# A change to a kernel

A Trainium2 kernel in raw Bass. Each change is traced through the code before it is run; then its result is given, and at the end why.

## The inputs

From the reference program:

~~~python
D_MODEL = 2048
BATCH = 1
SEQ = 256
DEPTH = 2
MIX = D_MODEL
D_MLA = MIX // 2
D_CONV = MIX - D_MLA
N_HEADS = 8
NOPE_DIM = 128
ROPE_DIM = 64
V_DIM = D_MLA // N_HEADS
QK_DIM = NOPE_DIM + ROPE_DIM
Q_LORA = 512
KV_LORA = 256
ROPE_THETA = 10000.0
Q_BLOCK = 128
CONV_K = 31
IN_COLS = Q_LORA + KV_LORA + ROPE_DIM + D_MLA + 2 * D_CONV + D_CONV
EPS = 1e-6
DEPTH_2 = 1
GRID_W = 64
D_MIX = D_MODEL
NH_A = 4
DH_A = D_MIX // 2 // NH_A
W_A = NH_A * DH_A
NH_B = 8
DH_B = (D_MIX - W_A) // NH_B
W_B = NH_B * DH_B
CHUNK = 64
WIN_ROWS_MAX = 8
WIN_COLS = 16
D_FF = ((8 * D_MODEL // 3 + 255) // 256) * 256
CONV_W = 3
N_MOD = 6
N_GATES = 4 * NH_A
IN_SIZES = (W_A, W_A, W_A, W_A, N_GATES, W_B, W_B, W_B)
IN_COLS_2 = sum(IN_SIZES)
IN_SPLITS = tuple(int(s) for s in np.cumsum(IN_SIZES)[:-1])
_drawn_inputs = setup_inputs
def setup_inputs(seed=0):
    out = dict(first_inputs(seed))
    for name, value in second_inputs(seed + 1).items():
        if name != "x":
            out[name + "_2"] = value
    return out
def setup_inputs(seed=0):
    import zlib
    import numpy as np
    out = dict(_drawn_inputs(seed))
    spreads = {}
    factors = {'ada_b': 2.794,
     'q_lat_g': 8.0,
     'kv_lat_g': 3.987,
     'q_norm_g': 8.0,
     'k_norm_g': 8.0,
     'glu_b': 8.0,
     'dw_b': 5.653,
     'conv_ln_g': 3.042,
     'conv_ln_b': 8.0,
     'b_pw': 5.612,
     'g_norm1_2': 8.0,
     'g_head_a_2': 45.2,
     'rpb_2': 8.0,
     'g_norm2_2': 8.0,
     'conv_b_2': 23.698,
     'g_final_2': 8.595}
    for name, (base, spread) in spreads.items():
        noise = np.random.default_rng([zlib.crc32(name.encode()), seed]).standard_normal(out[name].shape)
        drawn = base * np.exp(spread * noise) if base else spread * noise
        out[name] = __import__('jax').numpy.asarray(drawn.astype(out[name].dtype))
    for name, factor in factors.items():
        out[name] = (out[name] * factor).astype(out[name].dtype)
    return out
~~~

## The kernel

This version passes the check below. Parts that the changes do not touch are left out, as marked.

~~~python
from contextlib import ExitStack
import math
import concourse.bass as bass
from concourse import mybir
F32 = mybir.dt.float32
F32R = mybir.dt.float32r
I32 = mybir.dt.int32
ALU = mybir.AluOpType
ACT = mybir.ActivationFunctionType
AX_X = mybir.AxisListType.X
P = 128
T = 256
TT = T // P
DM = 2048
KT = DM // P
# ... lines 16 to 21 left out
CT = DC // P
# ... lines 23 to 35 left out
GROUP = 2048
AC = 1024
CB2 = GROUP // AC
AU = DM * CB2 // P
AC_T = AC // P
ASLOTS = 4
FSLOTS = 8
PAD = 2 * GRID - 1
HEADS_AHEAD = 4
MLSTM_FIRST = 3
MEAN_STEPS = (2, 8, 13)
LAST_MEAN_STEP = 1
# ... lines 48 to 54 stand in the diff
UP_FIRST = 8
HALF_STEPS = 8
ROPE_THETA = 10000.0
ROUND = 1.5 * 2.0 ** 23
PI_IN = 3.1415925
TWO_PI = (6.28125, 1.93500518798828125e-3, 3.01991598195675e-7)
class Product:
    def __init__(self, name, weights, blocks, cols, units, body, kind, hi, lo, col, ada=None, early=False):
# ... lines 63 to 72 left out
def program(nc, a, out):
    ctx = ExitStack()
    base = -(-nc.sbuf_base // 32) * 32
    with ctx:
        def at(name, kb, shape, dt=F32):
            return nc.alloc_sbuf_tensor_at(name, shape, dt, offset=base + int(kb * 1024))
# ... lines 79 to 85 left out
        xT = at("xT", 64, [P, KT, T])
        h_hi = at("h_hi", 80, [P, KT, T], F32R)
        h_lo = at("h_lo", 96, [P, KT, T], F32R)
        q_tok = at("q_tok", 80, [P, TT, NH, QK])
        k_tok = at("k_tok", 92, [P, TT, NH, QK])
        v_tok = at("v_tok", 104, [P, TT, DC])
        k_sq = at("k_sq", 80, [P, TT * NH, QK])
        probT = at("probT", 96, [P, 2, TT, T])
# ... lines 94 to 105 stand in the diff
        ss = at("ss", 118 + 448 / 1024, [P, 2, TT * NH])
        inv_freq = at("inv_freq", 118 + 576 / 1024, [P, HALF])
        pos_i = at("pos_i", 118 + 704 / 1024, [P, TT], I32)
        pos_f = at("pos_f", 118 + 736 / 1024, [P, TT])
# ... lines 110 to 119 stand in the diff
        causal = at("causal", W0 + 24, [P, TT, T])
        g_qk = at("g_qk", W0 + 26, [P, LAYERS, 2, QK])
        dwT = at("dwT", W0 + 29, [P, LAYERS, CT, TAPS])
        cosT = at("cosT", W0 + 31, [P, TT, HALF])
        sinT = at("sinT", W0 + 31.25, [P, TT, HALF])
        krope = at("krope", W0 + 31.5, [P, TT, ROPE])
        W1 = W0 + 32
        mixsrc = at("mixsrc", W1, [P, KT, T])
        gate, cgate = mixsrc[:, 0:CT, :], mixsrc[:, CT:KT, :]
        scr = at("scr", W1, [P, KT, T])
        x_tok = at("x_tok", W1, [P, TT, DM])
        sq12 = at("sq12", W1 + 16, [P, 3, 2, T])
        sq3 = at("sq3", W0 + 28, [P, 3, 2, T])
        sq4 = at("sq4", 80, [P, 3, 2, T])
        sq_of = {1: sq12, 2: sq12, 3: sq3, 4: sq4}
        kropeT = at("kropeT", W1 + 8, [ROPE, T])
        UW = TAPS - 1 + T
        u_pad = at("u_pad", W1 + 16, [P, CT, UW])
# ... lines 138 to 143 stand in the diff
        h_full = at("h_full", W2 + 8, [P, KT, T])
        dw_rows = at("dw_rows", W2, [TAPS, LAYERS, DC])
        qnT = at("qnT", W2, [P, NH, T])
        knT = at("knT", W2 + 8, [P, NH, T])
        qrT = at("qrT", W2 + 16, [P, NH, T])
        krT = at("krT", W2 + 24, [P, NH, T])
        q_sq = at("q_sq", W2, [P, TT * NH, QK])
        ln_sq = at("ln_sq", W2 + 12, [P, CT, T])
# ... lines 152 to 154 left out
        B1 = W0 + 28
        lower = at("lower", W0 + 26, [P, TT, T])
        scr2 = at("scr2", B1, [P, KT, T])
        qaT = at("qaT", B1, [P, CT, T])
        qbT = at("qbT", B1 + 8, [P, NH, T])
        kbT = at("kbT", B1 + 16, [P, NH, T])
        vb_tok = at("vb_tok", B1 + 24, [P, TT, DC])
        bias = at("bias", B1 + 32, [P, 2, NH, ROWS, GRID])
        logit2 = at("logit2", B1 + 48, [P, HEADS_AHEAD, TT, T])
        probT2 = at("probT2", B1 + 56, [P, 2, TT, T])
        zrow = at("zrow", B1 + 60, [P, P])
# ... lines 166 to 172 stand in the diff
        hA_hi = at("hA_hi", B1 + 52, [P, CT, T], F32R)
        hA_lo = at("hA_lo", B1 + 16, [P, CT, T], F32R)
        g_T = at("g_T", 111, [4 * NHA, T])
        g_bias = at("g_bias", 80.25, [NHA, 4])
        i_row = at("i_row", 81, [NHA, 2, T])
        f_row = at("f_row", 83, [NHA, 2, T])
        l_row = at("l_row", 85, [NHA, 2, T])
        b_row = at("b_row", 87, [NHA, 2, T])
# ... lines 181 to 189 left out
        G_hi = at("G_hi", W0, [P, FT, T], F32R)
        G_lo = at("G_lo", W0 + 44, [P, FT, T], F32R)
        glu = at("glu", 116, [P, 2, T])
        y_tok = at("y_tok", W0 + 44, [P, TT, DM])
        fin = at("fin", W0, [P, KT, T])
        banks_g = [[bank(f"gemm{p}{q}") for q in range(2)] for p in range(2)]
        stat = bank("stat")
        bankS, bankT, bankO = bank("bankS"), bank("bankT"), bank("bankO")
        ring3 = [bankS, bankT, bankO]
# ... lines 199 to 205 left out
        ada_used = sem("ada_used")
        ada_zeroed = sem("ada_zeroed")
        halves_done = sem("halves_done")
# ... lines 209 to 217 left out
        stat_read = sem("stat_read")
# ... lines 219 to 224 left out
        gap_summed = sem("gap_summed")
# ... lines 226 to 232 left out
        conv_tap = sem("conv_tap")
# ... lines 234 to 276 left out
        full = [(k, UK) for k in range(0, KT, UK)]
# ... lines 278 to 334 left out
        after = {id(g): n for g, n in zip(prods, prods[1:] + [None])}
        PA, PB, PC = 236, 348, 476
        groups = []
        for n in range(12):
            if n < 6:
                groups.append((a["ada_w"][n // 3], n % 3, 118 * (n // 3) + 16 * (n % 3)))
            else:
# ... lines 342 to 348 stand in the diff
        uses += ["norm3", "mod11", "norm4"]
        USE = {n: i for i, n in enumerate(uses)}
        def stat_write(pe, use):
            if USE[use]:
                pe.wait_ge(stat_read, USE[use])
        def stat_wait(e, use):
            e.wait_ge(stat_ready, USE[use] + 1)
        X_TR, PAR_TR, KR_TR, QK_TR, Y_TR = 0, 8, [11, 28], [12, 29], 45
        par_sources = []
        for l in range(LAYERS):
            par_sources.append([a[n][l] for n in ("ada_b", "norm_g", "q_lat_g", "kv_lat_g", "glu_b", "dw_b",
                                                  "conv_ln_g", "conv_ln_b", "b_pw")])
        par_sources.append([a["b_ada_2"][0], a["g_norm1_2"][0]])
        par_sources.append([a["g_head_a_2"][0], a["g_norm2_2"][0], a["g_final_2"], a["conv_b_2"][0], a["conv_w_2"][0, 0]])
        par_sources.append([a["conv_w_2"][0, 1], a["conv_w_2"][0, 2]])
        n_const = sum(len(v) for v in par_sources) + 3 * LAYERS + 2
# ... lines 365 to 375 stand in the diff
        def none(i, k):
            pass
        def bodies(e, g, step):
            n = g.blocks // g.body
            if n > 1:
                with e.Fori(0, n) as i:
                    for k in range(g.body):
# ... lines 383 to 436 left out
        def ada_pieces(before, u, units):
# ... lines 438 to 443 left out
            return [(n, i * per + f, i * per + f, f, i * (per // ASLOTS) + ((AU * (n - 2) + f) // ASLOTS + 2 * AU // FSLOTS + 1))
# ... lines 445 to 447 left out
        def _(sp):
            def ada_load_first(n, j):
                slot = (AU * n + j) % FSLOTS
# ... lines 451 to 455 left out
            def load(g, i, k, before=None, _=None, __=None):
                if g is G["upa"] and before[0] is not g:
                    sp.wait_ge(hA_ready, NHA)
                for u, (k0, nk) in enumerate(g.units):
# ... lines 460 to 466 left out
                    for m, j, row, f, _ in ada_pieces(before, u, len(g.units)):
                        if before[0] is G["upa"]:
                            wait_full(sp, G["out2a"], 1, G["out2a"].body - 1)
                        sp.wait_ge(ada_used, j + (AU * m - ASLOTS + 1))
                        ada_load(m, row, f)
            for n in range(2):
                for j in range(AU):
                    if n or j >= FSLOTS:
                        sp.wait_ge(ada_used, AU * n + j - FSLOTS + 1)
# ... lines 476 to 486 left out
        def _(pool):
            steps = [0]
            def link(ins):
                steps[0] += 1
                ins.then_inc(pool_step, 1)
                pool.wait_ge(pool_step, steps[0])
            pool.memset(ident[:], 0.0).then_inc(ident_zero, 1)
            pool.wait_ge(ident_zero, 1)
# ... lines 495 to 501 stand in the diff
                ins = pool.affine_select(out=causal[:, t, :], in_=causal[:, t, :], compare_op=ALU.is_ge,
                                         fill=FAR, base=P * t, pattern=[[-1, T]], channel_multiplier=1)
            ins.then_inc(mask_done, 1)
            pool.wait_ge(mask_done, 1)
            for l in range(LAYERS):
                wait_out(pool, G["pw", l])
                link(pool.memset(qrT[ROPE:P], 0.0))
                pool.memset(krT[ROPE:P], 0.0).then_inc(rope_padded, 1)
# ... lines 510 to 516 stand in the diff
                ins = pool.affine_select(out=lower[:, t, :], in_=lower[:, t, :], compare_op=ALU.is_ge,
                                         fill=FAR, base=-P * t, pattern=[[1, T]], channel_multiplier=-1)
            ins.then_inc(mask_done, 1)
            nrow = NH * (2 * WIN_ROWS - 1)
            link(pool.memset(zrow[:], 0.0))
            pool.dma_start(rpb_pad, zrow[0:nrow, 0:PAD]).then_inc(pad_stored, 16)
            pool.wait_ge(pad_stored, 16)
            mid = GRID - WIN_COLS
# ... lines 525 to 543 left out
                                        base=(GRID - 1) + near - 1 - WIN_COLS,
                                        pattern=[[0, nv], [-1, outer]], channel_multiplier=-1)
                ins.then_inc(bias_masked, 1)
            wait_out(pool, G["mg"])
            link(pool.memset(sel[:], 0.0))
            link(pool.affine_select(out=sel[:], in_=sel[:], compare_op=ALU.not_equal, fill=1.0, base=0,
                                    pattern=[[-1, NHA], [0, P]], channel_multiplier=1))
            pool.dma_start(g_bias[:], a["b_gates_2"][0].rearrange("(k r) -> r k", r=NHA),
# ... lines 552 to 558 stand in the diff
            def link(ins):
                steps[0] += 1
                ins.then_inc(act_step, 1)
                act.wait_ge(act_step, steps[0])
            for n, v in enumerate((a["c"], a["c_2"])):
                act.dma_start(c_raw[:, n, :], v[0].rearrange("(k j) -> k j", j=AU).unsqueeze(1).to_broadcast(
                    [DM // AU, CB2, AU])).then_inc(c_loaded, 16)
            act.dma_start(x_tok[:], a["x"][0].rearrange("(t p) n -> p t n", p=P)).then_inc(x_loaded, 16)
            act.wait_ge(c_loaded, 32)
            act.activation(c_act[:], c_raw[:], ACT.Silu).then_inc(silu_done, 1)
# ... lines 569 to 621 left out
            def norm_root(r, buf):
                if r == 0:
                    act.wait_ge(tr_read, X_TR + 8)
                    for t in range(KT):
                        act.activation(buf[:, t, :], xT[:, t, :], ACT.Square).then_inc(sq_ready, 1)
                stat_wait(act, f"norm{r}")
                act.activation(rstd[:, 0, :], stat[:, 0:T], ACT.Sqrt, scale=1.0 / DM,
                               bias=eps_t[:]).then_inc(stat_read, 1)
            def norm(r, buf, shift):
                if r:
                    norm_root(r, buf)
                if shift is not None:
                    for t in range(KT):
                        act.wait_ge(t_ready, KT * r + t + 1)
                        act.activation(h_hi[:, t, :], buf[:, t, :], ACT.Identity,
                                       bias=mod[:, shift, t:t + 1]).then_inc(h_hi_ready, 1)
# ... lines 638 to 669 left out
            tr_copy(PAR_TR, par[:, 0:PB])
            tr_copy(PAR_TR + 1, par[:, PB:PB + 216])
# ... lines 672 to 676 left out
            for l in range(LAYERS):
                p0 = 118 * l
                norm(l, scr, 3 * l)
                g = G["lat", l]
                def full_copy(_, v, l=l):
                    if v < KT // 2:
                        for t in (2 * v, 2 * v + 1):
                            ins = act.activation(h_full[:, t, :], scr[:, t, :], ACT.Identity, bias=mod[:, 3 * l, t:t + 1])
                        if v == KT // 2 - 1:
# ... lines 686 to 690 left out
                def gate_of_u(i, k, g, l=l, p0=p0):
# ... lines 692 to 695 left out
                    for q in range(2):
                        ins = act.activation(sig[:, q, :], half(g, k, q), ACT.Sigmoid,
                                             bias=par[:, bass.ds(i * 2 + p0 + 78 + q + (4 if g is G["ub", l] else 0), 1)])
# ... lines 699 to 701 left out
                for s, (use, n) in enumerate(((f"lat_q{l}", QLORA), (f"lat_kv{l}", KVLORA))):
# ... lines 703 to 718 left out
                act.wait_ge(stat_read, USE[f"mean{l}"] + 1)
# ... lines 720 to 724 left out
                def channel_norm(_, n, l=l, p0=p0):
                    if n == VAR_STEP + 1:
                        stat_wait(act, f"var{l}")
                        act.activation(rstd[:, 0, :], stat[:, 0:T], ACT.Sqrt, scale=1.0 / DC,
                                       bias=eps_t[:]).then_inc(stat_read, 1)
                    if n == VAR_STEP + 3:
                        for c in range(CT):
                            if c % 4 == 0:
                                act.wait_ge(ln_scaled, 2 * l + c // 4 + 1)
                            act.activation(conv[:, c, :], conv[:, c, :], ACT.Silu, scale=par[:, p0 + 94 + c:p0 + 95 + c],
                                           bias=par[:, p0 + 102 + c:p0 + 103 + c]).then_inc(un_ready, 1)
# ... lines 736 to 756 left out
            norm(2, scr2, 6)
# ... lines 758 to 813 left out
            norm(3, scr2, 9)
            def glu_act(i, k, g, i0):
                for q in range(2):
                    if k == 0:
                        wait_read(act, g, i, 0, q)
                        act.activation(glu[:, q, :], glu[:, q, :], ACT.Gelu,
                                       bias=par[:, bass.ds(i * 2 + 2 * i0 + PB + 40 + q, 1)]).then_inc(glu_out, 1)
# ... lines 821 to 826 left out
            norm(4, fin, None)
# ... lines 828 to 830 left out
        def _(dve):
            steps = [0]
            def link(ins):
                steps[0] += 1
                ins.then_inc(dve_step, 1)
                dve.wait_ge(dve_step, steps[0])
            def ada_zero(n):
                dve.memset(acc_of(n)[:], 0.0).then_inc(ada_zeroed, 1)
                dve.wait_ge(ada_zeroed, n + 1)
            def ada_add(n, j, m, fixed, rounds):
                slot, acc = fixed % ASLOTS, acc_of(n)[:]
                dve.wait_ge(ada_loaded[slot], rounds * 16)
                dve.wait_ge(ada_used, j + AU * n)
                dve.scalar_tensor_tensor(out=acc, in0=(ada_late if n == 11 else ada_raw)[:, slot, :],
                                         scalar=c_act[:, 0 if n < 6 else 1, bass.ds(m, 1)],
                                         in1=acc, op0=ALU.mult, op1=ALU.add).then_inc(ada_used, 1)
            def mod_out(n):
                stat_wait(dve, f"mod{n}")
                b = groups[n][2]
                ins = dve.tensor_tensor(by_half(mod[:, n, :]), summed_halves(stat), by_half(par[:, b:b + KT]), ALU.add)
                ins.then_inc(stat_read, 1)
                dve.wait_ge(stat_read, USE[f"mod{n}"] + 1)
            def ada_start(n):
                for j in range(AU):
                    slot, c = (AU * n + j) % FSLOTS, slice(j % 2 * AC, (j % 2 + 1) * AC)
                    acc = acc_of(n)[:, c]
                    dve.wait_ge(ada_loaded[slot], 16 * ((AU * n + j) // FSLOTS + 1))
                    if n or j >= 2:
                        dve.wait_ge(ada_used, j + (AU * n - 1))
                    dve.scalar_tensor_tensor(out=acc, in0=first_slot(slot)[:, 0, :], scalar=c_act[:, 0, j:j + 1],
                                             in1=acc, op0=ALU.mult, op1=ALU.add).then_inc(ada_used, 1)
# ... lines 862 to 878 left out
            def through(g, finish=none, beside=None):
                if g.ada is not None and g.ada[1] == 0:
                    if g.ada[0] in ZEROED_POOL:
                        dve.wait_ge(ada_zeroed, g.ada[0] + 1)
# ... lines 883 to 885 left out
            def norm_root(r):
                dve.wait_ge(stat_read, USE[f"norm{r}"] + 1)
                link(dve.reciprocal(rstd[:, 0, :], rstd[:, 0, :]))
            def norm(r, buf, gain, scale, shift):
                if r:
                    norm_root(r)
                if r in GAP_MOD:
                    dve.wait_ge(gap_summed, r)
                    b = groups[GAP_MOD[r]][2]
                    link(dve.tensor_tensor(by_half(mod[:, GAP_MOD[r], :]), summed_halves(bankO), by_half(par[:, b:b + KT]), ALU.add))
                if scale is not None:
                    link(dve.scalar_tensor_tensor(out=gainA[:], in0=mod[:, scale, :], scalar=1.0,
                                                  in1=par[:, gain:gain + KT], op0=ALU.add, op1=ALU.mult))
                    per_tile = gainA[:]
                else:
                    per_tile = par[:, gain:gain + KT]
                for t in range(KT + 2):
                    if t < KT:
                        dve.scalar_tensor_tensor(out=buf[:, t, :], in0=xT[:, t, :], scalar=per_tile[:, t:t + 1],
                                                 in1=rstd[:, 0, :], op0=ALU.mult, op1=ALU.mult).then_inc(t_ready, 1)
                    if t >= 2 and shift is not None:
                        c = t - 2
                        dve.wait_ge(h_hi_ready, KT * r + c + 1)
                        dve.scalar_tensor_tensor(out=h_lo[:, c, :], in0=buf[:, c, :], scalar=mod[:, shift, c:c + 1],
                                                 in1=h_hi[:, c, :].bitcast(F32), op0=ALU.add,
                                                 op1=ALU.subtract).then_inc(h_ready, 1)
            def attention(at_, lg, scale, mask_of, finish):
                def stage(_, s):
                    h = s
                    if h < NH:
# ... lines 916 to 920 left out
                        link(dve.reduce_max(negmax[:, b, :], lg[:, b], AX_X))
# ... lines 922 to 932 left out
                    if 0 <= h < NH:
                        dve.wait_ge(o_ready, NH * at_ + h + 1)
                        finish(h, bankO[:, 0:T]).then_inc(o_read, 1)
# ... lines 936 to 941 left out
            def residual(g, n, first=0, r=None):
                if r is not None:
                    dve.memset(sq_of[r][:, 1:3], 0.0).then_inc(sq_summed, 1)
                def finish(i, k):
                    if r is not None:
                        total = sq_of[r][:, 2]
                        dve.wait_ge(sq_ready, i * (2 * g.body) + (KT * r + 2 * k))
                        dve.wait_ge(sq_summed, i * g.body + (9 * (r - 1) + k + 1))
                        dve.tensor_tensor(total, total, sq_of[r][:, (k + 1) % 2], ALU.add).then_inc(sq_summed, 1)
                    wait_full(dve, g, i, k)
                    for q in range(2):
                        x = tile_of(xT, i, k, q, g.body, first)
                        ins = dve.scalar_tensor_tensor(out=x, in0=half(g, k, q), scalar=col_of(mod[:, n, :], i, k, q, g.body, first),
                                                       in1=x, op0=ALU.mult, op1=ALU.add)
                        freed(ins, g, k)
                return finish
# ... lines 958 to 964 stand in the diff
            link(dve.tensor_copy(pos_f[:], pos_i[:]))
            for t in range(TT):
                ins = dve.tensor_scalar(wrap[:, 0, t, :], inv_freq[:], pos_f[:, t:t + 1], None, ALU.mult)
            link(ins)
            turns, ang = wrap[:, 1], wrap[:, 0]
            link(dve.tensor_scalar(turns, ang, 0.5 / math.pi, ROUND, ALU.mult, ALU.add))
            link(dve.tensor_scalar(turns, turns, ROUND, None, ALU.subtract))
# ... lines 972 to 982 left out
            mod_out(0)
            ada_zero(2)
            mod_out(1)
            prep(prods[0], 0, 0)
            for l in range(LAYERS):
                p0 = 118 * l
                norm(l, scr, p0 + 48, 3 * l + 1, 3 * l)
# ... lines 990 to 992 left out
                def value_of_u(i, k, g, l=l, p0=p0):
                    first = 4 if g is G["ub", l] else 0
                    if k == 0:
                        return
                    wait_full(dve, g, i, k)
                    wait_read(dve, g, i, 0, 1)
                    for q in range(2):
                        dst = u_pad[:, bass.ds(i * 2 + q + first, 1), TAPS - 1:UW].rearrange("p a b -> p (a b)")
                        ins = dve.scalar_tensor_tensor(out=dst, in0=half(g, k, q),
                                                       scalar=par[:, bass.ds(i * 2 + p0 + 70 + q + first, 1)],
# ... lines 1003 to 1009 stand in the diff
                    ins = dve.scalar_tensor_tensor(out=lat[:, j, :], in0=lat[:, j, :], scalar=par[:, p0 + 64 + j:p0 + 65 + j],
                                                   in1=rstd[:, 0 if j < 4 else 1, :], op0=ALU.mult, op1=ALU.mult)
                ins.then_inc(lat_ready, 1)
                through(G["ub", l], lambda i, k: value_of_u(i, k, G["ub", l]))
                def convolve(steps, l=l, p0=p0):
                    for n in steps:
                        pair, k = divmod(n, TAPS)
                        for c in range(2):
                            ch = 2 * pair + c
                            acc, src = conv[:, ch, :], u_pad[:, ch, k:k + T]
                            w = dwT[:, l, ch, k:k + 1]
                            if k == 0:
                                ins = dve.tensor_scalar(acc, src, w, par[:, p0 + 86 + ch:p0 + 87 + ch], ALU.mult, ALU.add)
                            else:
                                dve.wait_ge(conv_tap, CT * TAPS * l + 2 * (n - 1) + c + 1)
                                ins = dve.scalar_tensor_tensor(out=acc, in0=src, scalar=w, in1=acc,
                                                               op0=ALU.mult, op1=ALU.add)
                            ins.then_inc(conv_tap, 1)
                wait_out(dve, G["ub", l])
# ... lines 1029 to 1034 stand in the diff
                dve.wait_ge(conv_tap, CT * TAPS * (l + 1))
                mean = stat[:, 0:T].unsqueeze(1).to_broadcast([P, CT, T])
                dve.scalar_tensor_tensor(out=conv[:], in0=mean, scalar=-1.0 / DC, in1=conv[:], op0=ALU.mult,
                                         op1=ALU.add).then_inc(stat_read, 1)
                def qk_sums(s, sq, l=l):
                    dve.wait_ge(qk_squared, 2 * l + s + 1)
                    dve.reduce_sum(ss[:, s, :], sq[:], AX_X).then_inc(qk_ss, 1)
                def qk_scale(s, x, gain, l=l):
# ... lines 1043 to 1062 left out
                def channel_norm(_, n, l=l):
                    if n == VAR_STEP + 2:
                        dve.wait_ge(stat_read, USE[f"var{l}"] + 1)
# ... lines 1066 to 1075 left out
                def pw_out(i, k, g=g, p0=p0):
                    wait_full(dve, g, i, k)
                    for q in range(2):
                        c = 2 * k + q
                        freed(dve.scalar_tensor_tensor(out=cgate[:, c, :], in0=half(g, k, q),
                                                       scalar=par[:, p0 + 110 + c:p0 + 111 + c], in1=cgate[:, c, :],
                                                       op0=ALU.add, op1=ALU.mult), g, k)
                    if k == 1:
                        qk_scale(1, q_tok, 0)
# ... lines 1085 to 1091 stand in the diff
                def attend_and_split(_, s, attend=attend):
                    attend(0, s)
                    j = 4 * (s - STAGES - 1)
                    if 0 <= j < CT:
                        split_lo(gate[:, j:j + 4, :], m_hi[:, j:j + 4, :], m_lo[:, j:j + 4, :])
# ... lines 1097 to 1102 stand in the diff
            through(G["kb"])
            through(G["vb"])
            wait_out(dve, G["vb"])
            dve.wait_ge(bias_masked, 2)
            flip = lambda x: x.rearrange("p (r c) -> p r c", c=GRID)
            attend = attention(2, logit2, P ** -0.5, lambda h: bias[:, :, h].rearrange("p t r c -> p t (r c)"),
                               lambda h, o: dve.tensor_copy(flip(qbT[:, h, :])[:, :, ::-1], flip(o)))
            def attend_and_sum(_, s, attend=attend):
                attend(_, s)
                if s == MOD_STEP + 1:
                    mod_out(8)
# ... lines 1114 to 1118 left out
            mod_out(9)
# ... lines 1120 to 1146 left out
            def head_output(n):
# ... lines 1148 to 1157 left out
                dve.tensor_tensor(dst, pairT(bankO[:]), inv, ALU.mult).then_inc(num_read, 1)
# ... lines 1159 to 1182 left out
            def head_norm(h):
                dve.wait_ge(stat_read, USE[f"hA{h}"] + 1)
                link(dve.reciprocal(hstd[:, h % 2, :], hstd[:, h % 2, :]))
                for c in (2 * h, 2 * h + 1):
                    ins = dve.scalar_tensor_tensor(out=hA[:, c, :], in0=hA[:, c, :], scalar=par[:, PB + c:PB + c + 1],
# ... lines 1188 to 1200 left out
            norm(3, scr2, PB + 8, 10, 9)
            def glu_dve(i, k, g, i0):
                wait_full(dve, g, i, k)
                for q in range(2):
                    if k == 0:
                        src, acc = half(g, k, q), glu[:, q, :]
                        w = [par[:, bass.ds(i * 2 + 2 * i0 + first + q, 1)] for first in (PB + 84, PC, PC + FT)]
                        dve.tensor_scalar(acc, src, w[1], None, ALU.mult).then_inc(glu_tap, 1)
                        dve.wait_ge(glu_tap, i * 4 + (4 * i0 + 2 * q + 1))
                        dve.scalar_tensor_tensor(out=acc[:, 1:T], in0=src[:, 0:T - 1], scalar=w[0], in1=acc[:, 1:T],
                                                 op0=ALU.mult, op1=ALU.add).then_inc(glu_tap, 1)
                        dve.wait_ge(glu_tap, i * 4 + (4 * i0 + 2 * q + 2))
                        ins = dve.scalar_tensor_tensor(out=acc[:, 0:T - 1], in0=src[:, 1:T], scalar=w[2],
                                                       in1=acc[:, 0:T - 1], op0=ALU.mult, op1=ALU.add)
# ... lines 1215 to 1226 left out
            mod_out(11)
            through(G["upb"], lambda i, k: glu_dve(i, k, G["upb"], UP_FIRST))
            through(G["down"], residual(G["down"], 11, r=4))
            norm(4, fin, PB + 24, None, None)
        @block.tensor
        def _(pe):
# ... lines 1233 to 1270 left out
            def summed(use, tiles, cols=T):
                stat_write(pe, use)
                for n, x in enumerate(tiles):
                    last = pe.matmul(stat[:, 0:cols], ones[:], x, start=(n == 0), stop=(n == len(tiles) - 1))
                last.then_inc(stat_ready, 1)
            def reduce_mod(n):
                pe.wait_ge(ada_used, AU * (n + 1))
# ... lines 1278 to 1287 stand in the diff
                for t in range(KT):
                    pe.wait_ge(sq_ready, t + 1)
# ... lines 1290 to 1298 stand in the diff
                pe.wait_ge(sq_summed, 9 * r)
                for q in range(2):
# ... lines 1301 to 1313 stand in the diff
                return ring3[n % 3]
            def attention(at_, scores, v_of, lg, pt, skip=False):
                def stage(_, s):
                    if s < NH:
                        if s:
                            pe.wait_ge(max_ready, NH * at_ + s)
                        scores(s).then_inc(scores_ready, 1)
                    h = s - 5
                    if 0 <= h < NH:
# ... lines 1323 to 1326 left out
                        for kt in range(TT):
                            q0 = kt * P if skip else 0
                            last = pe.matmul(bankO[:, q0:T], v_of(h, kt), pt[:, n % 2, kt, q0:T],
# ... lines 1330 to 1332 left out
                    if 0 <= h < NH:
# ... lines 1334 to 1337 left out
                        for kt in range(TT):
                            for t in range(kt if skip else 0, TT):
                                last = pe.transpose(bankT[:, kt * T + t * P:kt * T + (t + 1) * P],
                                                    lg[:, n % HEADS_AHEAD, t, kt * P:(kt + 1) * P], ident[:])
# ... lines 1342 to 1346 left out
            for b in range(8):
                dst = tr_bank(X_TR + b)
                for j in range(2):
                    for t in range(TT):
                        kt = 2 * b + j
                        last = pe.transpose(dst[:, j * T + t * P:j * T + (t + 1) * P], x_tok[:, t, kt * P:(kt + 1) * P], ident[:])
# ... lines 1353 to 1355 left out
            for b, ss_ in enumerate(((0, 1, 2), (3, 4))):
                dst = tr_bank(PAR_TR + b)
                c = 0
                for s in ss_:
                    n = sum(v.shape[0] for v in par_sources[s]) // P
                    last = pe.transpose(dst[:, c:c + n], par_rows[0:n, s, :], ident[0:n, 0:n])
# ... lines 1362 to 1364 left out
            for l in range(LAYERS):
                for c in range(CT):
                    j = (l * CT + c) * TAPS
                    last = pe.matmul(dst[:, j:j + TAPS], dw_rows[:, l, c * P:(c + 1) * P], ident[0:TAPS, 0:TAPS],
                                     start=True, stop=True)
            last.then_inc(tr_ready, 1)
            pe.wait_ge(halves_done, 1)
            reduce_mod(0)
            reduce_mod(1)
            for l in range(LAYERS):
                if l:
                    norm(l)
                multiply(G["lat", l], ready=(h_ready, lambda t: KT * l + t), by_tile=True)
                multiply(G["krope", l])
                multiply(G["ua", l])
                wait_out(pe, G["krope", l])
                dst = tr_bank(KR_TR[l])
# ... lines 1382 to 1392 stand in the diff
                    if pair == 0:
                        stat_write(pe, f"mean{l}")
                    pe.wait_ge(conv_tap, CT * TAPS * l + 2 * TAPS * (pair + 1))
                    for c in (2 * pair, 2 * pair + 1):
                        last = pe.matmul(stat[:, 0:T], ones[:], conv[:, c, :], start=(c == 0), stop=(c == CT - 1))
                    if pair == CT // 2 - 1:
                        last.then_inc(stat_ready, 1)
                multiply(G["cgate", l], lambda _, n: mean(MEAN_STEPS.index(n)) if n in MEAN_STEPS else None)
                pe.wait_ge(lat_ready, l + 1)
                multiply(G["kv", l])
                def variance(_, n):
                    if n == LAST_MEAN_STEP:
                        mean(CT // 2 - 1)
                    if n == VAR_STEP:
                        pe.wait_ge(ln_squared, l + 1)
# ... lines 1408 to 1414 stand in the diff
                    c0, c1 = ((0, NOPE), (NOPE, QK))[b // 8]
                    for j in range(2):
                        for t in range(TT):
                            last = pe.transpose(dst[0:c1 - c0, j * T + t * P:j * T + (t + 1) * P],
                                                (q_tok, k_tok)[b // 4 % 2][:, t, 2 * (b % 4) + j, c0:c1], ident[:])
                    last.then_inc(tr_ready, 1)
                pe.wait_ge(tr_read, QK_TR[l] + 16)
                def scores(h):
                    for t in range(TT):
                        keys = (t + 1) * P
                        o = bankS[:, t * T:t * T + keys]
                        pe.matmul(o, qnT[:, h, t * P:(t + 1) * P], knT[:, h, 0:keys], start=True, stop=False)
                        last = pe.matmul(o, qrT[:, h, t * P:(t + 1) * P], krT[:, h, 0:keys],
                                         start=False, stop=True)
                    return last
                wait_out(pe, G["pw", l])
# ... lines 1431 to 1436 stand in the diff
            multiply(G["qb"], ready=(h_ready, lambda t: KT * 2 + t), by_tile=True)
            multiply(G["kb"])
            multiply(G["vb"])
            wait_out(pe, G["vb"])
            def scores2(h):
                for t in range(TT):
                    last = pe.matmul(bankS[:, t * T:(t + 1) * T], qbT[:, h, t * P:(t + 1) * P], kbT[:, h, :],
# ... lines 1444 to 1446 left out
            def attend_and_sum(_, s, attend=attend):
                attend(_, s)
                if s == MOD_STEP:
                    reduce_mod(8)
# ... lines 1451 to 1455 left out
            reduce_mod(9)
# ... lines 1457 to 1459 left out
            def mlstm(_, s):
                if s == 0:
                    for kind, dst in enumerate((bankT, bankS)):
                        for d in range(2):
                            c = 2 * NHA * d + NHA * kind
                            last = pe.matmul(dst[0:NHA, d * T:(d + 1) * T], ident[0:4 * NHA, c:c + NHA], g_T[:],
                                             start=True, stop=True)
                    last.then_inc(rows_ready, 1)
                elif s == MLSTM_FIRST:
# ... lines 1469 to 1471 left out
                    for d in range(2):
                        for t in range(TT):
                            j = (d * TT + t) * NHA
                            last = pe.matmul(stat[:, j:j + NHA], i_row[:, d, t * P:(t + 1) * P], ident[0:NHA, 0:NHA],
# ... lines 1476 to 1495 left out
                else:
                    for d in range(2):
# ... lines 1498 to 1502 left out
                        for j in range(2):
                            for t in range(TT):
                                c = h * DHA + j * P
                                last = pe.matmul(bankO[:, j * T:(j + 1) * T], va_tok[:, t, c:c + P], wts[:, d, t, :],
# ... lines 1507 to 1513 left out
            norm(3)
            multiply(G["upa"], ready=(h_ready, lambda t: KT * 3 + t), by_tile=True)
            reduce_mod(11)
# ... lines 1517 to 1519 left out
            norm(4)
            for b in range(8):
                dst = tr_bank(Y_TR + b)
                for j in range(4):
                    kt = 4 * (b % 4) + j
                    if b < 4:
                        pe.wait_ge(t_ready, KT * 4 + kt + 1)
                    last = pe.transpose(dst[:, j * P:(j + 1) * P], fin[:, kt, (b // 4) * P:(b // 4 + 1) * P], ident[:])
# ... lines 1528 to 1545 left out
~~~

## The check

Each version is built for the chip and then run in the instruction-level simulator with its race detector on. The run must end, and the outputs must be finite and agree with the reference within bounds. A version can fail by a data race, a semaphore race, a deadlock, NaN or inf, wrong values, a read of memory that it has not written, or a refusal by the build. The simulator fills memory that was never written with NaN and refuses most reads of bytes that still belong to an earlier tile.

## Change 1, to the kernel above

~~~diff
--- before.py
+++ after.py
@@ -48,7 +48,7 @@
 VAR_STEP = 3
 STAGES = NH + 5
 GAP_MOD = {1: 4, 2: 7, 3: 10}
-GAP_FIRST = 3
+GAP_FIRST = 5
 ZEROED_EARLY = (2,)
 ZEROED_POOL = (5, 11)
 MOD_STEP = 1
@@ -94,12 +94,14 @@
         m_hi = at("m_hi", 96, [P, CT, T], F32R)
         m_lo = at("m_lo", 104, [P, CT, T], F32R)
         ident = at("ident", 112, [P, P])
-        ones = at("ones", 112.5, [P, P])
-        par = at("par", 113, [P, 564])
+        ones_and_halves = at("ones_and_halves", 112.5, [P, P + CB2])
+        ones, halves_of = ones_and_halves[:, 0:P], ones_and_halves[:, P:P + CB2]
+        par = at("par", 113 + 32 / 1024, [P, 564])
         mod = at("mod", 115.25, [P, 12, KT])
         rstd = at("rstd", 116, [P, 2, T])
         gainA = at("gainA", 118, [P, KT])
         eps_t = at("eps_t", 118 + 64 / 1024, [P, 1])
+        c_act = at("c_act", 118 + 96 / 1024, [P, 2, AU])
         negmax = at("negmax", 118 + 352 / 1024, [P, HEADS_AHEAD, TT])
         sums = at("sums", 118 + 384 / 1024, [P, HEADS_AHEAD, TT])
         rsums = at("rsums", 118 + 416 / 1024, [P, HEADS_AHEAD, TT])
@@ -110,10 +112,8 @@
         W0 = 118.75
         ada_raw = at("ada_raw", W0, [P, ASLOTS, AC])
         ada_first = at("ada_first", 96, [P, FSLOTS - ASLOTS, AC])
-        ada_acc = at("ada_acc", W0 + 16, [P, AC])
-        c_raw = at("c_raw", W0 + 20, [P, 2, AU])
-        c_act = at("c_act", W0 + 20.25, [P, 2, AU])
-        halves_of = at("halves_of", W0 + 20.5, [P, P])
+        ada_even = at("ada_even", W0 + 16, [P, AC])
+        ada_odd = at("ada_odd", W0 + 20, [P, AC])
         ada_acc1 = at("ada_acc1", 80, [P, 2 * AC])
         ada_acc0 = at("ada_acc0", 88, [P, 2 * AC])
         ada_late = at("ada_late", W0 + 72, [P, ASLOTS, AC])
@@ -138,6 +138,7 @@
         ropet = at("ropet", W1 + 16, [P, 4, TT, NH, HALF])
         logit = at("logit", W1 + 16, [P, HEADS_AHEAD, TT, T])
         par_rows = at("par_rows", W1 + 16, [P, 5, P])
+        c_raw = at("c_raw", W1 + 20, [P, 2, AU])
         W2 = W1 + 16 + CT * UW * 4 / 1024
         lat = at("lat", W2, [P, 6, T])
         lat_sq = at("lat_sq", W1, [P, 6, T])
@@ -166,7 +167,6 @@
         hA = at("hA", B1 + 16, [P, CT, T])
         kaT = at("kaT", B1 + 24, [P, CT, T])
         va_tok = at("va_tok", B1 + 32, [P, TT, DC])
-        ada_acc9 = at("ada_acc9", B1 + 48, [P, AC])
         oaT = at("oaT", B1 + 40, [P, CT, T])
         hA_sq = at("hA_sq", B1 + 48, [P, 2, T])
         hstd = at("hstd", B1 + 50, [P, 2, T])
@@ -342,7 +342,7 @@
                 groups.append((a["w_ada_2"][0], n - 6, PA + 16 * (n - 6)))
         uses = ["norm0", "mod0", "mod1"]
         for l in range(LAYERS):
-            uses += ([f"norm{l}"] if l else []) + [f"mod{2 + 3 * l}", f"lat_q{l}", f"lat_kv{l}", f"mean{l}", f"var{l}",
+            uses += ([f"norm{l}"] if l else []) + [f"lat_q{l}", f"lat_kv{l}", f"mod{2 + 3 * l}", f"mean{l}", f"var{l}",
                      f"mod{3 + 3 * l}"]
         uses += ["norm2", "mod8", "mod9", "cols"]
         uses += [u for h in range(NHA) for u in (f"den{h}_0", f"den{h}_1", f"hA{h}")]
@@ -365,11 +365,11 @@
         def first_slot(slot):
             return ada_raw[:, slot:slot + 1, :] if slot < ASLOTS else ada_first[:, slot - ASLOTS:slot - ASLOTS + 1, :]
         def acc_of(n):
-            return {0: ada_acc0, 1: ada_acc1, 9: ada_acc9}.get(n, ada_acc)
+            return {0: ada_acc0, 1: ada_acc1}.get(n, (ada_even, ada_odd)[n % 2])
         def by_half(x):
             return x.rearrange("p (c j) -> p c j", c=CB2)
         def summed_halves(x):
-            return x[:, 0:KT].rearrange("p (j c) -> p c j", c=CB2)
+            return x[:, P - CB2:P - CB2 + KT].rearrange("p (j c) -> p c j", c=CB2)
         def rows_of(n):
             w, grp, _ = groups[n]
             return w[:, grp * GROUP:(grp + 1) * GROUP].rearrange("(k j) (c n) -> k c j n", j=AU, c=CB2)
@@ -495,7 +495,6 @@
             pool.affine_select(out=ident[:], in_=ident[:], compare_op=ALU.not_equal, fill=1.0, base=0,
                                pattern=[[-1, P]], channel_multiplier=1).then_inc(ident_done, 1)
             pool.memset(eps_t[:], EPS)
-            link(pool.memset(halves_of[:], 0.0))
             pool.memset(ones[:], 1.0).then_inc(ones_done, 1)
             link(pool.memset(causal[:], 0.0))
             for t in range(TT):
@@ -510,7 +509,7 @@
                 pool.wait_ge(rope_padded, l + 1)
                 if l + 1 < LAYERS:
                     pool.wait_ge(gap_summed, l + 1)
-                    pool.memset(ada_acc[:], 0.0).then_inc(ada_zeroed, 1)
+                    pool.memset(acc_of(GAP_MOD[l + 1] + 1)[:], 0.0).then_inc(ada_zeroed, 1)
             wait_out(pool, G["outm", LAYERS - 1])
             link(pool.memset(lower[:], 0.0))
             for t in range(TT):
@@ -552,7 +551,7 @@
                            allow_slow_non_contiguous=True).then_inc(gate_bias_loaded, 16)
             pool.memset(one_row[:], 1.0).then_inc(sel_done, 1)
             pool.wait_ge(gap_summed, 3)
-            pool.memset(ada_acc[:], 0.0).then_inc(ada_zeroed, 1)
+            pool.memset(acc_of(GAP_MOD[3] + 1)[:], 0.0).then_inc(ada_zeroed, 1)
         @block.scalar
         def _(act):
             steps = [0]
@@ -958,7 +957,7 @@
             ada_zero(0)
             dve.wait_ge(ident_done, 1)
             dve.wait_ge(ones_done, 1)
-            dve.reduce_sum(halves_of[:, 0:CB2], ident[:].rearrange("p (k c) -> p c k", c=CB2), AX_X).then_inc(halves_done, 1)
+            dve.reduce_sum(halves_of, ident[:].rearrange("p (k c) -> p c k", c=CB2), AX_X).then_inc(halves_done, 1)
             dve.wait_ge(silu_done, 1)
             ada_start(0)
             dve.wait_ge(const_loaded, 16 * n_const)
@@ -1003,7 +1002,6 @@
                                                        in1=sig[:, q, :], op0=ALU.add, op1=ALU.mult)
                         freed(ins, g, k)
                 through(G["ua", l], lambda i, k: value_of_u(i, k, G["ua", l]))
-                mod_out(3 * l + 2)
                 dve.wait_ge(stat_read, USE[f"lat_kv{l}"] + 1)
                 link(dve.reciprocal(rstd[:], rstd[:]))
                 for j in range(6):
@@ -1029,6 +1027,7 @@
                 dve.wait_ge(u_done, l + 1)
                 conv_steps, split = CT // 2 * TAPS, 2 * len(full) * 4
                 through(G["gate", l], none, lambda _, v: convolve(range(2 * v, 2 * v + 2)))
+                mod_out(3 * l + 2)
                 through(G["cgate", l], none, lambda _, v: convolve(range(split + 6 * v, min(split + 6 * v + 6, conv_steps))))
                 through(G["kv", l])
                 stat_wait(dve, f"mean{l}")
@@ -1085,7 +1084,6 @@
                     if k == 2:
                         qk_rotate(1, q_tok)
                 through(g, pw_out)
-                mod_out(3 * l + 3)
                 dve.wait_ge(mask_done, 1)
                 attend = attention(l, logit, QK ** -0.5, lambda h: causal[:],
                                    lambda h, o: dve.tensor_tensor(gate[:, h, :], o, gate[:, h, :], ALU.mult))
@@ -1097,6 +1095,7 @@
                 through(G["outca", l], residual(G["outca", l], 3 * l + 2), attend_and_split)
                 through(G["outcb", l], residual(G["outcb", l], 3 * l + 2, DM // 2 // P),
                         lambda _, s: attend_and_split(_, s + HALF_STEPS))
+                mod_out(3 * l + 3)
                 through(G["outm", l], residual(G["outm", l], 3 * l + 2, r=l + 1))
             norm(2, scr2, PA + 96, 7, 6)
             through(G["qb"])
@@ -1278,10 +1277,10 @@
                 stat_write(pe, f"mod{n}")
                 acc = acc_of(n)
                 n_acc = acc.shape[1] // AC
-                for t in range(AC_T):
+                for t in reversed(range(AC_T)):
                     for j in range(n_acc):
                         last = pe.matmul(stat[:, CB2 * t:CB2 * t + P], acc[:, j * AC + t * P:j * AC + (t + 1) * P],
-                                         halves_of[:], start=(j == 0), stop=(j == n_acc - 1))
+                                         ones_and_halves[:, CB2:], start=(j == 0), stop=(j == n_acc - 1))
                 last.then_inc(stat_ready, 1)
             def norm_first(buf):
                 stat_write(pe, "norm0")
@@ -1290,9 +1289,10 @@
                     last = pe.matmul(stat[:, 0:T], ones[:], buf[:, t, :], start=(t == 0), stop=(t == KT - 1))
                 last.then_inc(stat_ready, 1)
             def norm(r):
+                acc = acc_of(GAP_MOD[r]) if r in GAP_MOD else None
                 def mod_tiles(ts):
                     for t in ts:
-                        last = pe.matmul(bankO[:, CB2 * t:CB2 * t + P], ada_acc[:, t * P:(t + 1) * P], halves_of[:],
+                        last = pe.matmul(bankO[:, CB2 * t:CB2 * t + P], acc[:, t * P:(t + 1) * P], ones_and_halves[:, CB2:],
                                          start=True, stop=True)
                     return last
                 stat_write(pe, f"norm{r}")
@@ -1301,13 +1301,13 @@
                     pe.matmul(stat[:, 0:T], ones[:], sq_of[r][:, 2, q, :], start=(q == 0), stop=False)
                 if r in GAP_MOD:
                     pe.wait_ge(ada_used, AU * (GAP_MOD[r] + 1))
-                    mod_tiles(range(GAP_FIRST))
+                    mod_tiles(reversed(range(GAP_FIRST, AC_T)))
                 for q in range(2):
                     pe.wait_ge(sq_ready, KT * (r + 1) - 1 + q)
                     last = pe.matmul(stat[:, 0:T], ones[:], sq_of[r][:, 1, q, :], start=False, stop=(q == 1))
                 last.then_inc(stat_ready, 1)
                 if r in GAP_MOD:
-                    mod_tiles(range(GAP_FIRST, AC_T)).then_inc(gap_summed, 1)
+                    mod_tiles(reversed(range(GAP_FIRST))).then_inc(gap_summed, 1)
             def tr_bank(n):
                 if n >= 3:
                     pe.wait_ge(tr_read, n - 2)
@@ -1382,11 +1382,11 @@
                 for t in range(TT):
                     last = pe.transpose(dst[:, t * ROPE:(t + 1) * ROPE], kropeT[:, t * P:(t + 1) * P], ident[0:ROPE, 0:ROPE])
                 last.then_inc(tr_ready, 1)
-                reduce_mod(3 * l + 2)
                 pe.wait_ge(lat_squared, l + 1)
                 summed(f"lat_q{l}", [lat_sq[:, j, :] for j in range(4)])
                 summed(f"lat_kv{l}", [lat_sq[:, j, :] for j in (4, 5)])
                 multiply(G["ub", l])
+                reduce_mod(3 * l + 2)
                 multiply(G["gate", l])
                 pe.wait_ge(h_full_ready, l + 1)
                 def mean(pair, l=l):
@@ -1408,7 +1408,6 @@
                         summed(f"var{l}", [ln_sq[:, c, :] for c in range(CT)])
                 multiply(G["q", l], variance)
                 multiply(G["pw", l], ready=(un_ready, lambda t: CT * l + t))
-                reduce_mod(3 * l + 3)
                 pe.wait_ge(qk_ready, 2 * l + 2)
                 for b in range(16):
                     dst = tr_bank(QK_TR[l] + b)
@@ -1431,6 +1430,7 @@
                 pe.wait_ge(rope_padded, l + 1)
                 attend = attention(l, scores, lambda h, kt: v_tok[:, kt, h * P:(h + 1) * P], logit, probT, skip=True)
                 multiply(G["outca", l], attend)
+                reduce_mod(3 * l + 3)
                 multiply(G["outcb", l], lambda _, s: attend(_, s + HALF_STEPS))
                 multiply(G["outm", l], ready=(mix_ready, lambda t: 2 * l + t // 4))
             norm(2)
~~~

### Trace

1. The diff, hunk by hunk.
- `GAP_FIRST` goes from 3 to 5.
- `ones` and `halves_of` become views of one `[P, P + CB2]` tensor at 112.5. `par` moves 32 bytes up. `c_act` moves to 118 + 96/1024.
- `ada_acc` becomes `ada_even` (W0+16) and `ada_odd` (W0+20), over the old `c_raw`, `c_act`, `halves_of`.
- `c_raw` moves to W1+20. `ada_acc9` goes.
- `uses` places mod 2/5 after `lat_kv`.
- `acc_of` alternates by parity. `summed_halves` reads from column P-CB2.
- Pool loses the `halves_of` memset; its two accumulator memsets take `acc_of(5)` and `acc_of(11)`.
- DVE: `reduce_sum` writes the view; `mod_out(3l+2)` moves after `gate`, `mod_out(3l+3)` after `outcb`.
- PE: tile order is reversed and the right operand is `ones_and_halves[:, CB2:]`; `reduce_mod(3l+2)` moves after `ub`, `reduce_mod(3l+3)` after `outca`.

2. Bytes. CB2 = 2048/1024 = 2 and AU = 2048*2/128 = 32. The joint tensor is 130*4 = 520 bytes from 115200, ending at 115720. `par` starts at 115744 and takes 564*4 = 2256, ending at 118000; `mod` starts at 118016. `c_act` is 2*32*4 = 256 bytes, offsets 96 to 352 past 118 KiB; `eps_t` ends at 68 and `negmax` begins at 352. `ada_odd` fills W0+20 to W0+24, where `causal` begins. No printed tensor overlaps these wrongly. The tensors of lines 152 to 154 and 181 to 189 are left out, so their places cannot be checked.

3. Do the reversed windows give the right columns? The right operand has 130-2 = 128 columns: 126 ones, then the two halves. Tile t writes columns 2t to 2t+127, with its halves at 2t+126 and 2t+127.
- t=7 writes 14..141, halves at 140, 141.
- t=6 writes 12..139, halves at 138, 139, leaving 140 and 141.
- t=0 writes 0..127, halves at 126, 127.

The result is columns 126..141, and `x[:, P - CB2:P - CB2 + KT]` is 126..141. Pairs (j c) keep the order j = t, so the values match the old layout. Ascending order would have been wrong, but `reversed` is at all three places.

4. Accumulation bits. For n = 0 and 1, `n_acc` is 2. The j=0 matmul has start and clears the bank's bits, as the Trainium skill's PSUM page says, sets its own window, and j=1 adds there before the next tile starts. Already finished columns lose bits only, not data. With `n_acc` 1 nothing adds. The ones columns hold finite sums that nobody reads.

5. The gap path. `mod_tiles(reversed(range(5, 8)))` runs 7, 6, 5, then after the stat group `reversed(range(5))` runs 4..0. All eight tiles are done in descending order. They go to `bankO`, while the stat group between them is in another bank, so its open sum keeps its bits. `acc = acc_of(GAP_MOD[r]) if r in GAP_MOD else None` leaves r=4 unused.

6. Who writes the operand before it is read? Pool's `memset(ones[:])` increments `ones_done`; DVE waits on it, then `reduce_sum(halves_of, ...)` increments `halves_done`; PE waits `halves_done` before `reduce_mod(0)`. Both parts are thus written and ordered. `ident_done` covers the reduction's input. The memset's removal leaves no unwritten column, since every column is ones or halves. Its `link` took its own wait with it, and the `steps` counter only counts links made, so later targets stay consistent.

7. `c_raw` at W1+20: `x_tok` ends at W1+16 and `par_rows` at W1+18.5, so neither early load touches it; `dw_rows` starts at W2 = W1+24.94. `u_pad` covers W1+16 to W1+24.94: channel 3 begins at 16+3*1144/1024 = 19.35, with padding to 19.47, and channel 4 begins at 20.47. Bytes 20 to 20.25 are therefore channel 3 data, not padding. They are written by DVE in `value_of_u`, far after `dve.wait_ge(silu_done, 1)`, which follows the only read of `c_raw`. The position of `wrap` is unseen, but DVE's printed `wrap` writes also follow that wait.

8. Accumulator reuse, parity by parity. Could a zero land before the previous reader?
- n=4 (even) after n=2: `mod_out(2)` on DVE waits `stat_ready`, before `cgate`. The old code shared one buffer with `mod_out(3)` before `outca`, so n=4 starts at `outca` or later.
- n=5 (odd) after n=3: Pool waits `gap_summed` 1, which PE raises after `reduce_mod(3)`.
- n=6 after n=4: DVE waits `gap_summed` 1 in `norm(1)`.
- n=7 after n=5: `mod_out(5)` precedes `cgate` of layer 1.
- n=8 after n=6: `mod_out(6)` precedes `outm`.
- n=9 after n=7: `gap_summed` 2 is waited in `norm(2)`.
- n=10 after n=8: both used the same buffer before, and `mod_out(8)` is unmoved.
- n=11 after n=9: Pool waits `gap_summed` 3, later than `reduce_mod(9)` on PE.

Neighbouring n never share a buffer, so the later reductions of 2, 3, 5 and 6 do not meet the next group's zero. That is what allows both moves.

9. The stat bank's order. PE: lat_q, lat_kv, `ub`, mod2, `gate`, then mean in `cgate` at step 2. This matches `uses`. `stat_write` for mod2 waits for lat_kv's read, which no DVE mod_out gates. `stat_write` for mean needs mod2's read; DVE does `mod_out(2)` between `gate` and `cgate`, having needed only `reduce_mod(2)`, issued before `gate`. DVE's wait on `USE["lat_kv"]+1` no longer counts mod2, and the index moved with the list. No cycle.

10. mod3: PE reduces after `outca`, waiting `ada_used` for 32*4 = 128 adds, and those adds precede `outca` on DVE by step 8. DVE goes through `outcb` before `mod_out(3)` and needs nothing from it there; PE's `outcb` does not touch stat. norm1's write waits on `USE["norm1"]`, and `mod_out(3)` precedes `outm` on DVE. Consumers: mod 2 and 5 serve the residuals of `outca` onward, after `cgate`. Mod 3 and 6 serve as shifts, read by ACT after `t_ready`, which DVE raises later.

11. End of the kernel: `G_hi` takes 1 KiB per tile from W0. `upa` covers UP_FIRST*2 = 16 tiles, up to W0+16, below both accumulators. `upb` writes from W0+16 only after `reduce_mod(11)` on PE and `mod_out(11)` on DVE. `ada_late` at W0+72 is untouched by the diff.

12. Weighing. The riskiest new access is the reversed overlapping windows together with the read at columns 126..141, closed by `for t in reversed(range(AC_T))`. The next is the odd accumulator, closed by the waits in step 8. What remains open is only a possible unseen tensor in W0+21 to W0+24 or in the gap below `negmax`. No fault was found in the printed lines; the forecast is a pass.

Verdict before the run: it passes the check (chance of passing: 87 in 100).

### Result

The version passed the check. It also gave the right result on a Trainium2 chip.

## Why change 1 passed

A near version failed with a data race:

~~~text
RaceCondition: Single-core race (core 0)
READ(c_act_81) without proper synchronization with prior op WRITE(conv_114) which is DVE instruction #496, but this READ is only synchronized with DVE instructions through #495.
Prior Instruction I-6029 : DVE TensorScalarPtr wait:S[conv_tap]>=248 out=[dt.float32@conv_114_set:[[2048, 128], [1, 2048]]] in=[dt.float32@stat_set:[[512, 128], [0, 8], [1, 256]], -0.0009765625, dt.float32@conv_114_set:[[2048, 128], [1, 2048]]] op0=AluOpType.mult reverse0=False op1=AluOpType.add reverse1=False apply_transpose=False is_tensor_scalar_addr=False is_scalar_tensor_tensor=True is_tensor_tensor_scan=False negate_second_output=False  update:S[stat_read]++1
[cut]
~~~

From that version to this one (the hunks that bear on the fault; 9 others are left out):

~~~diff
--- before.py
+++ after.py
@@ -95,10 +95,12 @@
         m_lo = at("m_lo", 104, [P, CT, T], F32R)
         ident = at("ident", 112, [P, P])
-        ones = at("ones", 112.5, [P, P])
-        par = at("par", 113, [P, 564])
+        ones_and_halves = at("ones_and_halves", 112.5, [P, P + CB2])
+        ones, halves_of = ones_and_halves[:, 0:P], ones_and_halves[:, P:P + CB2]
+        par = at("par", 113 + 32 / 1024, [P, 564])
         mod = at("mod", 115.25, [P, 12, KT])
         rstd = at("rstd", 116, [P, 2, T])
         gainA = at("gainA", 118, [P, KT])
         eps_t = at("eps_t", 118 + 64 / 1024, [P, 1])
+        c_act = at("c_act", 118 + 96 / 1024, [P, 2, AU])
         negmax = at("negmax", 118 + 352 / 1024, [P, HEADS_AHEAD, TT])
         sums = at("sums", 118 + 384 / 1024, [P, HEADS_AHEAD, TT])
@@ -113,7 +115,4 @@
         ada_even = at("ada_even", W0 + 16, [P, AC])
         ada_odd = at("ada_odd", W0 + 20, [P, AC])
-        c_raw = at("c_raw", W0 + 88, [P, 2, AU])
-        c_act = at("c_act", W0 + 88.25, [P, 2, AU])
-        halves_of = at("halves_of", W0 + 88.5, [P, P])
         ada_acc1 = at("ada_acc1", 80, [P, 2 * AC])
         ada_acc0 = at("ada_acc0", 88, [P, 2 * AC])
~~~

The easiest place to break was the home of `c_act`. `ada_add` reads `scalar=c_act[:, 0 if n < 6 else 1, bass.ds(m, 1)]` up to group 11, so those bytes must survive almost the whole kernel.

The near version put it at `W0 + 88.25`. The message pairs READ(c_act_81) with WRITE(conv_114), the mean subtraction `dve.scalar_tensor_tensor(out=conv[:], in0=mean, scalar=-1.0 / DC`. It reports DVE instructions synchronized only through #495, with the write at #496. The reader is likely `ada_add`. The address of `conv` is not printed, but the message shows the overlap. A wait there would not have saved the data: conv values would already sit in `c_act`. The printed code shows a second overlap: W2 = W0 + 56.9375, so `krT` spans W0 + 80.9375 to 88.9375 and covers `c_act` too.

Here `c_act` occupies bytes 96 to 352 past 118 KiB, between `eps_t` (ends at 68) and `negmax` (starts at 352). The halves, also long-lived, sit beside `ones` at 112.5. `c_raw`, needed only until Silu, may lie in scratch.

The right operand shared with `ones`, still 128 columns wide, holds because tiles run in `reversed(range(AC_T))`: tile t keeps columns 2t+126 and 2t+127, and later tiles end below them. The rule, from the code and the message, is that fixed addresses must not overlap while both contents are needed.

The trace in hindsight. The forecast was right. Step 2 decided it, placing `c_act` between `eps_t` and `negmax` and the 520-byte joint tensor below `par`; step 3 closed the reversed windows and step 8 the two accumulators. The counts hold: 115720, 115744, 118000, columns 126 to 141, channel 3 from W1 + 19.35.

Step 8's placing of group 4 ("starts at `outca` or later") is inferred from the old buffer sharing, and step 10 leans on it; the schedule lines are left out. Step 7 could not see `wrap`.

The pass settles, for this run in the simulator, the doubt about unseen tensors in W0+21 to W0+24 or below `negmax`. The chip run gave the right result separately.

To carry over. When a buffer moves in a kernel with hand-placed addresses, list its last read and compare its byte range with every tensor written before that read; a constant read until the last group needs bytes that no scratch tensor uses while the constant is needed.
